# A change to a kernel

A Trainium2 kernel in Tile. Each change is traced through the code before it is run; then its result is given, and at the end why.

## The inputs

From the reference program:

~~~python
D_MODEL = 2048
BATCH = 1
SEQ = 128
DEPTH = 1
DEC_BATCH = 1
DEC_SEQ = 512
PAST_LEN = 128
GRID_W = 64
MLA_HEADS = 8
QK_NOPE = 128
QK_ROPE = 64
V_HEAD = 128
Q_LORA = 512
KV_LORA = 256
MLA_WIDTH = MLA_HEADS * V_HEAD
ROPE_AXIS_FREQS = QK_ROPE // 4
ROPE_THETA = 10000.0
Q_BLOCK = 128
RWKV_HEADS = 16
RWKV_HEAD = 64
RWKV_WIDTH = RWKV_HEADS * RWKV_HEAD
DECAY_LORA = 64
ICLR_LORA = 64
GATE_LORA = 128
MIX_WIDTH = MLA_WIDTH + RWKV_WIDTH
OFF_KV = Q_LORA
OFF_KR = OFF_KV + KV_LORA
OFF_RW = OFF_KR + QK_ROPE
RW_COLS = 3 * RWKV_WIDTH + DECAY_LORA + ICLR_LORA + GATE_LORA
IN_COLS = OFF_RW + RW_COLS
D_FF = ((8 * D_MODEL + 3 * 256 - 1) // (3 * 256)) * 256
LN_EPS = 1e-5
RMS_EPS = 1e-6
GN_EPS = 64e-5
ALPHA = (2.0 * DEPTH) ** 0.25
BETA = (8.0 * DEPTH) ** -0.25
kernel_name = "hymba_mla_rwkv7_flow_step"
F32 = jnp.float32
~~~

The reference program's inputs, by name, type and shape:

~~~text
x_prompt: float32 [1, 128, 2048]
x_sample: float32 [1, 512, 2048]
cache_ckv: float32 [1, 1, 128, 256]
cache_krope: float32 [1, 1, 128, 64]
state_wkv_fwd: float32 [1, 1, 16, 64, 64]
state_wkv_bwd: float32 [1, 1, 16, 64, 64]
c: float32 [1, 2048]
c_ctx: float32 [2048]
w_mod: float32 [1, 2048, 12288]
b_mod: float32 [1, 12288]
w_in: float32 [1, 2048, 4160]
q_norm_g: float32 [1, 512]
kv_norm_g: float32 [1, 256]
w_uq: float32 [1, 512, 1536]
w_uk: float32 [1, 256, 1024]
w_uv: float32 [1, 256, 1024]
tok_shift_mu: float32 [1, 3328]
w0_fwd: float32 [1, 1024]
w_up_fwd: float32 [1, 64, 1024]
a0_fwd: float32 [1, 1024]
a_up_fwd: float32 [1, 64, 1024]
w0_bwd: float32 [1, 1024]
w_up_bwd: float32 [1, 64, 1024]
a0_bwd: float32 [1, 1024]
a_up_bwd: float32 [1, 64, 1024]
g_up: float32 [1, 128, 1024]
k_k: float32 [1, 1024]
k_a: float32 [1, 1024]
r_k: float32 [1, 1024]
gn_g: float32 [1, 1024]
gn_b: float32 [1, 1024]
w_out: float32 [1, 2048, 2048]
ln1_g: float32 [1, 2048]
ln1_b: float32 [1, 2048]
w_ffn_gate: float32 [1, 2048, 5632]
w_ffn_up: float32 [1, 2048, 5632]
w_ffn_down: float32 [1, 5632, 2048]
ln2_g: float32 [1, 2048]
ln2_b: float32 [1, 2048]
~~~

## The kernel

This version passes the check below. Parts that the changes do not touch are left out, as marked.

~~~python
import math
from contextlib import ExitStack
import concourse.bass as bass
import concourse.tile as tile
from concourse import mybir
from concourse._compat import with_exitstack
F32 = mybir.dt.float32
F32R = mybir.dt.float32r
AF = mybir.ActivationFunctionType
ALU = mybir.AluOpType
AX = mybir.AxisListType
PSUM = bass.MemoryType.PSUM
P = 128
NS = 512
NP = 128
NT = NS + NP
HN = NT // 2
NK = NT + NP
HK = NK // 2
# ... lines 20 to 23 left out
NPAIR = 8
C = 64
# ... lines 26 to 34 left out
for _n, _w in (("bmod", 192), ("qg", 4), ("kvg", 2), ("mu", 26), ("w0", 16), ("a0", 16), ("kk", 8), ("ka", 8),
# ... lines 36 to 39 left out
CST = {}
_off = 0
for _n, _w in (("ident", 128), ("gmask", 128), ("lmask", 32), ("par", 2), ("blk", 128), ("cen", 128), ("blk2", 2), ("sel", 2),
               ("ones", 1), ("rst", 384), ("rot", 128)):
    CST[_n] = (_off, _w)
# ... lines 45 to 48 left out
N_W = 6
N_RAW = 3
GROUPS = ((0, 2), (2, 2), (4, 4), (8, 4), (12, 4))
N_PART = 3
TURN = 0.5
W_HOP = 2.4
M_HOP = 4.9
FIRST = (8.0, 7.0, 6.0)
RANK_R = 0
RANK_S = 1
RANK_W = 2
RANK_A = 3
RANK_Q = 3
RANK_M = 4
HOPS = ({"load": 3.73, "pow": 3.84, "kk": 1.18, "dec": 1.25, "prep": 1.68, "vr": 2.17, "tv": 0.36, "bk": 0.36, "gram": 1.35,
         "inv": 12.0, "d32": 1.2, "d32b": 1.92, "d64": 1.44, "d64b": 1.44, "x": 0.48, "s": 0.85, "p": 0.72,
         "bon0": 0.92, "bon": 0.36, "cen0": 0.0, "cen": 0.36, "ysq": 0.28, "pow2": 3.84, "gup0": 0.0, "gup": 0.36,
         "wm": 5.98, "ev": 1.0, "sq": 3.77},
# ... lines 67 to 77 stand in the diff
NORM0 = "GV"
NORM1 = "GV"
N_PRE = 6
DONE0 = 0
E_OFF = 1
SP_END = 12
DONE1 = 0
LAST = 6
NORM2 = "GTGV"
NORM3 = "G"
class Tensor:
    def __init__(self, eng):
        self.eng, self.now = eng, 0.0
    def matmul(self, out, lhsT, rhs, start, stop, share=1.0):
        n = 1
        for s in rhs.shape[1:]:
            n *= s
        k, m = lhsT.shape[0], lhsT.shape[-1]
        if rhs.dtype == F32R and n >= 256:
            t = n
        else:
            t = 4 * max(n, 16) * (0.25 if m <= 32 and n > 64 else 0.7 if m <= 32 else 0.8 if m <= 64 else 1.0)
        self.now += share * t / 2400.0
        self.eng.matmul(out, lhsT, rhs, start=start, stop=stop)
    def transpose(self, out, x, ident):
        self.now += 0.11
        self.eng.transpose(out, x, ident)
# ... lines 105 to 107 left out
class Jobs:
    def __init__(self, pe):
        self.pe, self.live = pe, []
    def spawn(self, gen, rank):
        job = Job(gen, rank)
        job.ready = self.pe.now
        self.live.append(job)
        return job
    def step(self):
# ... lines 117 to 121 left out
        job = min((j for j in free if j.ready <= now), key=lambda j: j.rank)
        self.pe.now = now
        try:
            w = next(job.gen)
            job.ready = w if isinstance(w, Job) else self.pe.now + w
        except StopIteration as e:
            job.done, job.result = True, e.value
            self.live.remove(job)
    def run(self, until=None):
        while self.live and not (until and until.done):
            self.step()
@with_exitstack
def step_kernel(ctx: ExitStack, tc: tile.TileContext, a: dict, o: dict, upto: int = 99, npairs: int = NPAIR, dbg=None):
    nc = tc.nc
    HOP = dict(HOPS[0])
    V, A, G, DMA = nc.vector, nc.scalar, nc.gpsimd, nc.sync
    T = Tensor(nc.tensor)
    cp = ctx.enter_context(tc.tile_pool(name="cp", bufs=1))
    sctx = ExitStack()
    sp = sctx.enter_context(tc.tile_pool(name="sp", bufs=1))
    acc_ps = sctx.enter_context(tc.tile_pool(name="accps", bufs=2, space=PSUM))
    m_ps = sctx.enter_context(tc.tile_pool(name="mps", bufs=3, space=PSUM))
    dram = ctx.enter_context(tc.tile_pool(name="dram", bufs=1, space=bass.MemoryType.DRAM))
    uid = [0]
    def nm(s):
        uid[0] += 1
        return f"{s}_{uid[0]}"
    def tile_(name, n, tag, bufs, dtype=F32):
        return sp.tile([P, n], dtype, tag=tag, name=nm(name), bufs=bufs)
    rctx = ExitStack()
    rp = rctx.enter_context(tc.tile_pool(name="rp", bufs=1))
    def rtile(name, n, tag, bufs, dtype=F32):
        return rp.tile([P, n], dtype, tag=tag, name=nm(name), bufs=bufs)
    def slot(name, dtype=F32):
        return rtile(name, NT, "s", N_S, dtype)
    def edge(name):
        return tile_(name, 644, "e", N_E)
# ... lines 159 to 162 left out
    def acc():
        return acc_ps.tile([P, 2, 512], F32, tag="acc", name=nm("acc"))
    def mps():
        return m_ps.tile([P, 512], F32, tag="m", name=nm("m"))
    def xps():
        return m_ps.tile([P, 512], F32, tag="x", name=nm("x"), bufs=1)
    vec = cp.tile([P, NV], F32, name="vec")
    DMA.dma_start(out=vec, in_=a["vecs"])
    cst = sp.tile([P, CST["rot"][0]], F32, name="cst")
    DMA.dma_start(out=cst, in_=a["consts"][:, :CST["rot"][0]])
    def vcol(name, i=0, n=1):
        return vec[:, VEC[name][0] + i: VEC[name][0] + i + n]
    def con(name):
        return cst[:, CST[name][0]: CST[name][0] + CST[name][1]]
    ident = con("ident")
# ... lines 178 to 181 left out
    def ts(eng, out, x, s1, s2=None, op0=ALU.mult, op1=ALU.add):
# ... lines 183 to 186 left out
    def stt(out, x, s, y, op0, op1):
        V.scalar_tensor_tensor(out=out, in0=x, scalar=s, in1=y, op0=op0, op1=op1)
# ... lines 189 to 194 left out
    mu_h = derived("mu_h", vcol("mu", 0, 26), 26, 0.5, 0.0)
    mu_c = derived("mu_c", vcol("mu", 0, 26), 26, -1.0, 1.0)
    w0_h = derived("w0_h", vcol("w0", 0, 16), 16, 0.5, 0.0)
    a0_h = derived("a0_h", vcol("a0", 0, 16), 16, 0.5, 0.0)
    ka_h = derived("ka_h", vcol("ka", 0, 8), 8, 0.5, 0.0)
    ka_c = derived("ka_c", vcol("ka", 0, 8), 8, -0.5, 1.0)
    def load_raw(src):
        raw = tile_("raw", 512, "raw", N_RAW)[:, :src.shape[-1]]
        DMA.dma_start(out=raw, in_=src)
        return raw
    def split_w(r):
        n = r.shape[-1]
        hi = tile_("whi", 512, "whi", N_WS, F32R)[:, :n]
# ... lines 208 to 211 left out
    def split_x(x, mk, n=NT):
        hi, lo = mk("xh", F32R), mk("xl", F32R)
        A.copy(hi[:, :n], x)
        tt(V, lo[:, :n], x, hi[:, :n].bitcast(F32), ALU.subtract)
        return hi, lo
# ... lines 217 to 223 left out
    def granule(ps, w, g, xs):
        for k in range(4):
            kt = g * 4 + k
            yield from mm3(ps, w, k * P, xs[kt], kt == 0, kt == len(xs) - 1)
    class Weights:
        def __init__(self, srcs):
            self.srcs = iter(srcs)
            self.raw, self.ahead = None, None
            self.get()
            self.get()
        def get(self):
            w, self.ahead = self.ahead, None if self.raw is None else split_w(self.raw)
            src = next(self.srcs, None)
            self.raw = None if src is None else load_raw(src)
            return w
    def big(ps, ws, xs):
        for g in range(len(xs) // 4):
            yield from granule(ps, ws.get(), g, xs)
    def tiles(srcs, n, g0=0):
        return (src[g0 + g] for src in srcs for g in range(n))
    def run(gen):
        for _ in gen:
            pass
# ... lines 247 to 251 left out
    rms_s = cp.tile([P, 10], F32, name="rms_s")
    def wmod_first(n, c0, w):
        m = 1024 // w
        held = []
        for k in range(0, KT, m):
            raw = rtile("wm", 2 * NT, "w", N_W)[:, :1024].rearrange("p (k c) -> p k c", k=m)
            DMA.dma_start(out=raw, in_=a["w_mod"][n, k: k + m, :, c0: c0 + w].rearrange("k p c -> p k c"))
            held += [raw[:, j] for j in range(m)]
            if len(held) >= 4:
                yield W_HOP
                yield from held
                held = []
    def wmod_ahead(n):
        for k in range(0, KT, 4):
            raw = hp.tile([P, 2048], F32, tag="wm4", name=nm("wm4"), bufs=1).rearrange("p (k c) -> p k c", k=4)
            DMA.dma_start(out=raw, in_=a["w_mod"][n, k: k + 4].rearrange("k p c -> p k c"))
            yield HOP["wm"]
            for j in range(4):
                yield raw[:, j]
    def wmod_chunk(n, raws, c0=0, w=512):
        ps = xps()
        kt = 0
        for raw in raws:
            if isinstance(raw, float):
                yield raw
                continue
            g = kt % 4
            T.matmul(ps[32 * g: 32 * g + 32, :w], cs[:, 2 * kt: 2 * kt + 32], raw, start=kt < 4, stop=kt >= 12)
            kt += 1
        ev = edge("ev")
        V.tensor_copy(ev[:, :w], ps[:, :w])
        yield HOP["ev"]
        p2 = xps()
        nb = w // P
        for b in range(nb):
            T.matmul(p2[:, 2 * b: 2 * b + 2], ev[:, b * P: b * P + P], con("sel"), start=True, stop=True)
        m0 = 4 * n + c0 // P
        out = mod[:, m0: m0 + nb, :].rearrange("p a b -> p (a b)")
        kind = n // 4
        if kind in (1, 4):
            stt(out, p2[:, :2 * nb], 1.0, vcol("bmod", 2 * m0, 2 * nb), ALU.add, ALU.add)
        else:
            tt(V, out, p2[:, :2 * nb], vcol("bmod", 2 * m0, 2 * nb), ALU.add)
        if kind in (2, 5):
            ts(V, out, out, 1.0 / ALPHA, 0.0)
        yield 0.5
    def mcol(kind, kt, cond):
        return mod[:, kind * 16 + kt, cond: cond + 1]
    def modulate(x, h, mk, ks, kc, kt):
# ... lines 301 to 308 stand in the diff
    G.memset(cs, 0.0)
    ctt = hp.tile([P, KT, 2], F32, name="ctt")
    act(ctt, ct, AF.Tanh, scale=0.5)
# ... lines 312 to 318 stand in the diff
    def long(name):
        return rtile(name, 2 * NT, "w", N_W)
    def token_shift(p0, p1, mi, mk=edge):
        u, t, s = mk("u"), mk("t"), mk("us")
        G.memset(u[:, 0:1], 0.0)
        G.memset(u[:, 513:514], 0.0)
        G.memset(u[:, 642:643], 0.0)
        A.copy(u[:, 1:321], p0)
        A.copy(u[:, 321:513], p1[:, :192])
        A.copy(u[:, 514:642], p1[:, 192:320])
        tt(G, t[:, :641], u[:, 0:641], u[:, 2:643], ALU.add)
        act(s[:, :641], u[:, 1:642], AF.Copy, scale=mu_c[:, mi: mi + 1])
        c = mu_h[:, mi: mi + 1]
        stt(s[:, :641], t[:, :641], c, s[:, :641], ALU.mult, ALU.add)
        return ((slice(0, 256), s[:, :256]), (slice(256, 384), s[:, 513:641]), (slice(384, NT), s[:, 256:NS]))
    h1 = []
    xw, xa, xl = (rp.tile([P, NT], F32R, name=n) for n in ("xw", "xa", "xl"))
    sg_d = dram.tile([P, NT], F32, name="sg_d")
    ps0, ps1 = acc(), acc()
    part = [slot("part") for _ in range(N_PART)]
    jobs = Jobs(T)
    order = ExitStack()
    order.enter_context(tc.manual_schedule(engines={mybir.EngineType.PE}))
    def first_mods():
        for k0, nk in GROUPS:
            n, c0 = divmod(k0 * P, 512)
            for q in (n, 4 + n):
                yield from wmod_chunk(q, wmod_first(q, c0, nk * P), c0, nk * P)
            for kt in range(k0, k0 + nk):
                x, h = slot("x"), edge("h")
                DMA.dma_start(out=x, in_=a["xT"][kt])
                h1.append(modulate(x, h, hslot, 0, 1, kt))
    done = {"pair": 0}
    stats = []
    def shifted(f, p0, p1, mk=edge):
        i, j = divmod(f - 2, 3)
        for cols, t in token_shift(p0, p1, f, mk):
            DMA.dma_start(out=rkv_d[i][j][:, cols], in_=t)
        done["pair"] = (f - 1) // 3
# ... lines 358 to 374 left out
    def first_tiles():
        fs = (0, *range(2, 2 + N_PART), 1)
        ws = Weights(a["w_in"][f, k0 // 4][:, k0 % 4 * P: (k0 % 4 + nk) * P] for k0, nk in GROUPS for f in fs)
        for k0, nk in GROUPS:
            last = k0 + nk == KT
            while len(h1) < k0 + nk:
                yield 1.0
            yield M_HOP
            for f in fs:
                w = ws.get()
                if f < 2:
                    for k in range(nk):
                        kt = k0 + k
                        yield from mm3((ps0, ps1)[f], w, k * P, h1[kt], kt == 0, kt == KT - 1)
                    if last:
                        (low_rank, gate_input)[f]()
                    continue
                t = part[f - 2]
                for hs in (slice(0, HN), slice(HN, NT)):
                    ps = mps()[:, :HN]
                    for k in range(nk):
                        xh, xl_ = h1[k0 + k]
                        for i, (ww, xx) in enumerate(((w[0], xh), (w[0], xl_), (w[1], xh))):
                            T.matmul(ps, ww[:, k * P: k * P + P], xx[:, hs], start=k + i == 0, stop=k == nk - 1 and i == 2)
                    if k0:
                        tt(V, t[:, hs], ps, t[:, hs], ALU.add)
                    else:
                        A.copy(t[:, hs], ps)
                    yield 0.0
                if last:
                    shifted(f, t[:, :HN], t[:, HN:], edge if f % 2 else long)
# ... lines 406 to 413 stand in the diff
            if f < 26:
                shifted(f, ps[:, 0, :HN], ps[:, 1, :HN])
                continue
            t = edge("ain")
            A.copy(sv(t), pv(ps))
# ... lines 419 to 424 stand in the diff
        yield HOP["sq"]
        ss = stat_cols(q, con("ones"), 1)
        s_ = rms_s[:, 0:5] if j < 4 else rms_s[:, 5:10]
        if j in (0, 4):
            V.tensor_copy(s_, ss[:, :5])
        else:
            tt(V, s_, ss[:, :5], s_, ALU.add)
        if j in (3, 5):
            ts(V, s_, s_, 1.0 / (512, 256)[j // 4], RMS_EPS)
            tt(G, s_, s_, mhalf[:, :5], ALU.pow)
    def rows(h):
        return slice(64 * h, 64 * h + 64)
    def ch(t):
        return t.rearrange("p (c t) -> p c t", t=C)
    def cc(e):
        return slice(e * C, e * C + C)
    def hrow(h):
# ... lines 442 to 450 left out
    def inverse(mab, more=0.0):
# ... lines 452 to 458 left out
        tb = rtile("it", 272, "it", 1)
# ... lines 460 to 467 left out
        stt(m3, x3[:, :, 0:16], par[0], m3, ALU.mult, ALU.add)
        t3 = tb[:, :256].rearrange("p (t s) -> p t s", s=16)
        t8, m8 = (q.rearrange("p (r x) -> p r x", r=2)[:, :, :128].rearrange("p r (t s) -> p r t s", s=16) for q in (tb, m))
        for t in range(1, 8):
            pd = rtile("ip", 512, "ip", 1)[:, :2 * t * t].rearrange("p (r j s) -> p r j s", r=2, s=t)
            tt(V, pd, t8[:, :, 0:t, 0:t].rearrange("p r s j -> p r j s"),
               m8[:, :, t, 0:t].unsqueeze(2).broadcast_to([P, 2, t, t]), ALU.mult)
            V.tensor_reduce(out=t8[:, :, t, 0:t], in_=pd, op=ALU.add, axis=AX.X)
        lo8, hi8 = slice(0, 8), slice(8, 16)
        for l, r in ((m3[:, hi8, lo8], t3[:, lo8, lo8]), (t3[:, hi8, hi8], None)):
            pd = rtile("ip", 512, "ip", 1).rearrange("p (t j s) -> p t j s", t=8, s=8)
            r = t3[:, hi8, lo8] if r is None else r
            tt(V, pd, l.unsqueeze(2).broadcast_to([P, 8, 8, 8]),
               r.rearrange("p s j -> p j s").unsqueeze(1).broadcast_to([P, 8, 8, 8]), ALU.mult)
# ... lines 482 to 491 left out
        yield HOP["inv"] + more
# ... lines 493 to 500 left out
        lm = con("lmask").unsqueeze(1).broadcast_to([P, NCH, 32])
        tt(V, h10(pm[:, :HN]), d32(lambda pr, e, b: mab[pr, e, 32 * (b % 2): 32 * (b % 2) + 32], t), lm, ALU.mult)
        yield HOP["d32"]
# ... lines 504 to 508 left out
        yield HOP["d32b"]
        f4 = ch(full)
        pm = half5("pm")
        ps = mps()
# ... lines 513 to 520 left out
        yield HOP["d64"]
# ... lines 522 to 527 left out
        yield HOP["d64b"]
        return full
    SPL = ((0, 384), (384, 256))
    def stat_cols(sq, rhs, n, bank=mps):
        ps = bank()
# ... lines 533 to 535 left out
    def spread(st, n, ps2=None):
        outs = []
        w_ = P // n
        for q, (c0, w) in enumerate(SPL):
            ps = mps() if ps2 is None else ps2[:, q, :]
            for j in range(w // P):
                c = c0 // P + j
                for e in range(n):
                    lhs = st[:, c * n + e: c * n + e + 1].broadcast_to([P, w_])
                    T.matmul(ps[w_ * e: w_ * e + w_, j * P: j * P + P], lhs, ident, start=True, stop=True)
            outs.append(ps)
        return outs
    def rpow(src, n, eps, scale, floor=False):
        st = small("st")
        if floor:
            ts(V, st[:, :n], src, eps, None, ALU.max)
        else:
            ts(V, st[:, :n], src, scale, eps)
        rt = small("rt")
        tt(G, rt[:, :n], st[:, :n], mhalf[:, :n], ALU.pow)
# ... lines 556 to 558 left out
    def turn(v, s, j):
        return v if s == j else v[..., ::-1]
    def rwkv_load(i):
        sh = {"carry": rtile("cy", 2 * C, "cy", 1)}
        raw = load_raw(a["lora"][i])
        lw = sh["lw"] = rtile("lw", 512, "lw", 1, F32R)
        A.copy(lw, raw)
        for r_, c_ in ((slice(64, 128), slice(0, 256)), (slice(0, 64), slice(256, 512))):
            tt(V, lw[r_, c_], raw[r_, c_], lw[r_, c_].bitcast(F32), ALU.subtract)
# ... lines 568 to 572 left out
        act(kk, k, AF.Square, scale=vcol("kk", i))
        yield HOP["load"] + (FIRST[0] if i == 0 else 0.0)
        ss = stat_cols(kk, con("blk2"), 2)
        rn = rpow(ss[:, :10], 10, 1e-24, 0, floor=True)
        yield HOP["pow"]
        for (c0, w), ps in zip(SPL, spread(rn, 2)):
            stt(kk[:, c0: c0 + w], k[:, c0: c0 + w], vcol("kk", i), ps[:, :w], ALU.mult, ALU.mult)
        sh["ks"] = slot("ks")
        yield HOP["kk"]
        return sh
    def rwkv_decays(i, j, sh):
        k, kk, lw, ks = (sh[n] for n in ("k", "kk", "lw", "ks"))
        ld, ta = slot("ld"), slot("ta")
        for g, sg_ in enumerate(SEG):
# ... lines 587 to 589 left out
            both = [(t, lw[:, c0 + d * P: c0 + d * P + P], x, r_, b, mps()) for t, c0, x, r_, b in
                    ((ld, 0, xw, slice(0, 64), w0_h), (ta, 256, xa, slice(64, 128), a0_h))]
            for t, w, x, r_, b, ps in both:
                T.matmul(ps[:, :w_], w, x[:, sg_], start=True, stop=False)
            for t, w, x, r_, b, ps in both:
                T.matmul(ps[:, :w_], w[r_], xl[r_, sg_], start=False, stop=True, share=0.5)
            for t, w, x, r_, b, ps in both:
                act(turn(t[:, sg_], g, j), ps[:, :w_], AF.Tanh, bias=b[:, col: col + 1], scale=0.5)
            yield 2 * HOP["dec"]
        ts(V, ld, ld, -0.5 * EXPH, -0.5 * EXPH)
        for sg_ in SEG:
            V.tensor_tensor_scan(out=ld[:, sg_], data0=con("rst")[:, :sg_.stop - sg_.start], data1=ld[:, sg_], initial=0.0,
                                 op0=ALU.mult, op1=ALU.add)
# ... lines 603 to 608 left out
        for g, sg_ in enumerate(SEG):
            stt(nb[:, sg_], ta[:, sg_], 1.0, turn(kk[:, sg_], g, j), ALU.add, ALU.mult)
        ts(V, ta, ta, ka_h[:, i: i + 1], ka_c[:, i: i + 1])
        for g, sg_ in enumerate(SEG):
            tt(V, ta[:, sg_], ta[:, sg_], turn(k[:, sg_], g, j), ALU.mult)
        for g, sg_ in enumerate(SEG):
            n_ = ks[:, sg_]
            src = turn(ta[:, sg_], g, j)
# ... lines 617 to 641 left out
    def rwkv_turned(i, j, sh, u):
# ... lines 643 to 653 left out
        for e0, n in EG:
            ps = mps()
            for e in range(n):
                T.transpose(ps[:, e * P: e * P + P], nk[:, e0 + e].rearrange("p b t -> p (b t)"), ident)
            A.copy(bk[:, e0: e0 + n].rearrange("p c b t -> p (c b t)"), ps[:, :n * P])
            yield HOP["bk"]
    def rwkv_grams(i, j, sh, u):
        nk, pr, v = u["nk"], u["pr"], sh["v"]
        sv_, zv, u["bk"] = u["sv"], u["zv"], _ = wide("sv"), wide("zv"), wide("bk")
        mab, mrb = u["mab"], u["mrb"] = ch(slot("mab")), ch(slot("mrb"))
        def values(g):
# ... lines 665 to 667 left out
            for c in range(w_ // C):
                for h in range(2):
                    T.matmul(ps[hrow(h), cc(c)], src[rows(h), cc(c)], ident[rows(h), rows(h)], start=True, stop=True)
# ... lines 671 to 673 left out
        for n_, (e0, n) in enumerate(EG):
            es = slice(e0, e0 + n)
            both = [mps(), mps()]
            for e in range(n):
                for h in range(2):
                    for b in range(2):
                        T.matmul(both[b != h][rows(b), e * P: e * P + P], nk[rows(h), e0 + e, b, :],
                                 pr[h][rows(h), e0 + e].rearrange("p b t -> p (b t)"), start=True, stop=True, share=0.33)
            pa, pb = (ps[:, :n * P].rearrange("p (c b t) -> p c b t", b=2, t=C) for ps in both)
            A.copy(mab[:, es], pa[:, :, 0, :])
            for h in range(2):
                q = rows(1 - h)
                tt(V, pr[h][q, es].rearrange("p c b t -> p c (b t)"), pb[q].rearrange("p c b t -> p c (b t)"),
                   con("gmask")[q].unsqueeze(1).broadcast_to([C, n, P]), ALU.mult)
            tt(V, mrb[:, es], pa[:, :, 1, :], con("gmask")[:, C:].unsqueeze(1).broadcast_to([P, n, C]), ALU.mult)
            if n_:
                values(n_ - 1)
            yield 2 * HOP["gram"]
    EG = ((0, 4), (4, 4), (8, 2))
    def rwkv_chain(i, j, sh, u):
# ... lines 694 to 696 left out
        if j == 0:
            sh["fs"] = rtile("fs", 2 * C, "fs", 2)
            sh["y"] = slot("y")
        y, fs = sh["y"], sh["fs"]
        def lanes(e):
            return [q + e for q in first] + ([(4, 0)[j] + e] if e < 2 else [])
        def both(t, h, e):
# ... lines 704 to 706 left out
        def place(l, e):
            if l == 2:
                return sv_[:, lanes(e)[2] + 1] if e == 0 else fs[:, cc(j)]
# ... lines 710 to 731 left out
        for e in range(4):
# ... lines 733 to 741 left out
            for h in range(2):
                rh = rows(h)
                if 0 in ls:
                    tt(G, lane2(sd, h), both(sv_, h, e), dc[rh, first[0] + e: first[1] + e + 1: gap].unsqueeze(2).broadcast_to([C, 2, C]),
                       ALU.mult)
# ... lines 747 to 750 left out
            else:
                yield HOP["x"]
# ... lines 753 to 756 left out
            A.copy(both(zv, 0, e), lane2(psg, 0))
            V.tensor_copy(both(zv, 1, e), lane2(psg, 1))
# ... lines 759 to 761 left out
            yield HOP["s"]
# ... lines 763 to 769 left out
            for h in range(2):
                rh = rows(h)
                for l in ls:
                    dst = place(l, e)
                    dst = dst[rh, h, :] if len(dst.shape) > 2 else dst[rh]
                    stt(dst, pn[rh, cc(l)], dc[rh, qs_[l]: qs_[l] + 1], sd[rh, cc(l)], ALU.mult, ALU.add)
            if e < 3:
                yield HOP["p"]
        outputs(3)
        if j == 1:
            DMA.dma_start(out=o["states"][i], in_=fs)
    HV = [slice(0, HN), slice(HN, NT)]
    def rwkv_bonus(i, sh):
        r, v, ks = (sh[n] for n in ("r", "v", "ks"))
        stt(ks, ks, vcol("rk", i), r, ALU.mult, ALU.mult)
        yield HOP["bon0"]
        for hs in HV:
            ps = mps()
            T.matmul(ps[:, :HN], con("blk"), ks[:, hs], start=True, stop=True)
            tt(V, ks[:, hs], ps[:, :HN], v[:, hs], ALU.mult)
            yield HOP["bon"]
    def rwkv_post(i, sh):
        ks, y = sh["ks"], sh["y"]
        gw = rtile("gw", P, "gw", 1)
        DMA.dma_start(out=gw, in_=a["g_up"][i])
        ysq, sg = slot("ysq"), slot("sg")
        DMA.dma_start(out=sg, in_=sg_d)
        yield HOP["cen0"]
        for hs in HV:
            ps = mps()
            T.matmul(ps[:, :HN], con("cen"), y[:, hs], start=True, stop=True)
            act(ysq[:, hs], ps[:, :HN], AF.Square)
            V.tensor_copy(y[:, hs], ps[:, :HN])
            yield HOP["cen"]
        yield HOP["ysq"]
        ss = stat_cols(ysq, con("blk2"), 2)
        rn = rpow(ss[:, :10], 10, GN_EPS, 1.0 / 64)
        yield HOP["pow2"]
        for (c0, w), ps in zip(SPL, spread(rn, 2)):
            tt(V, y[:, c0: c0 + w], y[:, c0: c0 + w], ps[:, :w], ALU.mult)
        act(y, y, AF.Identity, bias=vcol("gnb", i), scale=vcol("gng", i))
        tt(G, y, y, ks, ALU.add)
        yield HOP["gup0"]
        for hs in HV:
            ps = mps()
            T.matmul(ps[:, :HN], gw, sg[:, hs], start=True, stop=True)
            tt(V, y[:, hs], y[:, hs], ps[:, :HN], ALU.mult)
            yield HOP["gup"]
        for out, src in ((slice(0, 256), slice(0, 256)), (slice(256, NS), slice(384, NT)), (slice(NS, NT), slice(256, 384))):
            DMA.dma_start(out=mix_d[8 + i][:, out], in_=y[:, src])
    def rwkv():
        def start(i):
            while done["pair"] <= i:
                yield 1.0
            sh = yield from rwkv_load(i)
            u = yield from rwkv_decays(i, 0, sh)
            return sh, u
        def beside_first(i, sh, last):
            if last:
                yield from rwkv_post(*last)
            return sh, (yield from rwkv_decays(i, 1, sh))
        def beside_second(i, sh):
            yield from rwkv_bonus(i, sh)
            if i + 1 < npairs:
                return (yield from start(i + 1))
        sh, u = yield from start(0)
        last = None
        for i in range(npairs):
            for j in range(2):
                yield from rwkv_prep(i, j, sh, u)
                yield from rwkv_grams(i, j, sh, u)
                turned = jobs.spawn(rwkv_turned(i, j, sh, u), TURN)
                side = jobs.spawn(beside_second(i, sh) if j else beside_first(i, sh, last), RANK_S)
                u["u"] = yield from inverse(u["mab"], FIRST[2] if i + j == 0 else 0.0)
                yield turned
                yield from rwkv_chain(i, j, sh, u)
                last = (i, sh)
                yield side
                if side.result:
                    sh, u = side.result
        yield from rwkv_post(*last)
    def wmods(first):
# ... lines 852 to 885 stand in the diff
            t = mk("araw")
# ... lines 887 to 899 stand in the diff
            c = ckv[j]
            A.copy(c[:, NT:NK], c[:, NS:NT])
            DMA.dma_start(out=o["ckv"][j], in_=c[:, NT:NK])
            DMA.dma_start(out=c[:, NS:NT], in_=a["ckv_c"][:, j, :])
            hi, lo = kslot("ch", F32R), kslot("cl", F32R)
            A.copy(hi, c)
# ... lines 906 to 911 stand in the diff
        rot = ap_.tile([P, P], F32, name="rot")
        DMA.dma_start(out=rot, in_=a["consts"][:, CST["rot"][0]:])
        def rope(x):
            ps = mps()
            T.matmul(ps, rot, x[:, :NS], start=True, stop=True)
            t = aslot("rp")
# ... lines 918 to 928 stand in the diff
        krl = [kslot("krl", F32R) for _ in range(2)]
        A.copy(krh, krs)
        for h in range(2):
            G.memset(krl[h][rows(1 - h)].bitcast(F32), 0.0)
# ... lines 933 to 940 stand in the diff
            for k in range(4):
                yield from mm3(ps, w, k * P, qn[k], k == 0, k == 3)
            return ps
        def rope_part():
            ps = yield from uq()
            q = aslot("qr")
            act(sv(q), pv(ps), AF.Copy, scale=SCALE)
            yield HOP["rope"]
            rope(q)
            t = aslot("qt")
            for h in range(2):
                DMA.dma_start(out=t[rows(1 - h)], in_=q[rows(h)])
            hi = aslot("qi", F32R)
            A.copy(hi, t)
            out = [aslot("qx", F32R) for _ in range(2)]
            for h in range(2):
                A.copy(out[h][rows(h)], q[rows(h)])
# ... lines 958 to 960 left out
        def nope_part():
            ps = yield from uq()
            hi, lo = aslot("qh", F32R), aslot("ql", F32R)
            act(sv(hi), pv(ps), AF.Copy, scale=SCALE)
            stt(sv(lo), pv(ps), SCALE, sv(hi).bitcast(F32), ALU.mult, ALU.subtract)
            return hi, lo
        def keys():
            wh, wl = aw.get()
            ps = acc()
# ... lines 970 to 976 left out
            hi, lo = kslot("kh", F32R), kslot("kl", F32R)
# ... lines 978 to 980 left out
        def values_of_pair():
            wh, wl = aw.get()
            vs = [kslot("vS"), kslot("vS")]
            for c0, n in ((0, 4), (4, 2)):
                ps = acc()
                for c in range(n):
                    i = 0
                    for k in range(2):
                        ws_ = slice(256 * k, 256 * k + 256)
                        ks_ = slice((c0 + c) * P, (c0 + c) * P + P)
# ... lines 991 to 994 left out
                for h in range(2):
                    (V.tensor_copy if h else A.copy)(
                        vs[h][:, c0 * P: (c0 + n) * P].rearrange("p (q c d) -> p q c d", q=n // 2, c=2),
# ... lines 998 to 1006 left out
        def prepare(hd):
            if hd % 2 == 0:
                qx = yield from rope_part()
                vs = yield from values_of_pair()
            else:
                qx, vs = (heads[hd - 1][n] for n in ("qx", "vs"))
            q = yield from nope_part()
            k = yield from keys()
            yield HOP["sc"]
            heads[hd] = dict(q=q, qx=qx, k=k, vs=vs, vS=vs[hd % 2], out=aslot("att"))
# ... lines 1017 to 1022 left out
        def scores(hd, qb):
            ps = acc()
# ... lines 1025 to 1027 left out
            p = aslot("P")
# ... lines 1029 to 1031 left out
        def prompt_scores(hd):
            hh = heads[hd]
            ps = mps()
            product(ps[:, :2 * P], hd, slice(NS, NT), slice(NS, NK))
            ps = ps[:, P:]
            p = hh["pp"] = ap_.tile([P, 2 * P], F32, tag="pp", name=nm("pp"), bufs=1)
            rc = softmax(ps[:, :P].unsqueeze(1), p[:, :P].unsqueeze(1))
            ts(G, p[:, :P], p[:, :P], rc, 0.0)
        def prompt_turn(hd):
            p = heads[hd]["pp"]
            ps = mps()
            T.transpose(ps[:, :P], p[:, :P], ident)
            A.copy(p[:, P:2 * P], ps[:, :P])
        def prompt_values(hd):
            hh = heads[hd]
            ps = mps()
            T.matmul(ps[:, :P], hh["vS"][:, NT:NK], hh["pp"][:, P:2 * P], start=True, stop=True)
            A.copy(hh["out"][:, NS:NT], ps[:, :P])
        def turned(p):
            pt = aslot("PT")
            pp = acc()
            for h_, (c0, w) in enumerate(SPL):
                for c in range(w // P):
                    T.transpose(pp[:, h_, c * P: c * P + P], p[:, c0 + c * P: c0 + c * P + P], ident)
            for h_, (c0, w) in enumerate(SPL):
                (V.tensor_copy if h_ else A.copy)(pt[:, c0: c0 + w], pp[:, h_, :w])
            return pt
        def values(hd, qb, pt):
            hh = heads[hd]
            qs = slice(qb * P, qb * P + P)
            if qb == 0:
                hh["po"] = xps()
            for c in range(5):
                T.matmul(hh["po"][:, qs], hh["vS"][:, c * P: c * P + P], pt[:, c * P: c * P + P], start=c == 0, stop=c == 4)
            if qb == 3:
                A.copy(hh["out"][:, :NS], hh["po"])
                DMA.dma_start(out=mix_d[hd], in_=hh["out"])
        yield from prepare(0)
        ps_ = [(yield from scores(0, 0)), (yield from scores(0, 1))]
        for n in range(32):
            hd, qb = divmod(n, 4)
            yield 3.0 if n + 2 >= 32 else HOP["turn"]
            pt = turned(ps_.pop(0))
            yield 0.0
            if qb == 1 and hd < 7:
                yield from prepare(hd + 1)
            if n + 2 < 32:
                ps_.append((yield from scores(*divmod(n + 2, 4))))
            if qb < 3:
                (prompt_scores, prompt_turn, prompt_values)[qb](hd)
# ... lines 1082 to 1088 stand in the diff
    rctx.close()
    if dbg and "mix" in dbg:
        for j in range(16):
            t = edge("dbg")
            DMA.dma_start(out=t[:, :NT], in_=mix_d[j])
            DMA.dma_start(out=dbg["mix"][j], in_=t[:, :NT])
    sctx.close()
    if upto < 4:
        return
    fp = ctx.enter_context(tc.tile_pool(name="fp", bufs=1, reuse_waits="tile"))
    b_ps = ctx.enter_context(tc.tile_pool(name="bps", bufs=8, space=PSUM, reuse_waits="tile"))
    def ftile(name, n, tag, bufs, dtype=F32):
        return fp.tile([P, n], dtype, tag=tag, name=nm(name), bufs=bufs)
    def fslot(name, dtype=F32):
        return ftile(name, NT, "fs", N_F, dtype)
    def tmp(name, dtype=F32):
        return ftile(name, HN, "ev", 8, dtype)
    def bank():
        return b_ps.tile([P, 512], F32, tag="b", name=nm("b"))
    idn = fp.tile([P, P], F32, name="idn")
    DMA.dma_start(out=idn, in_=a["consts"][:, CST["ident"][0]: CST["ident"][0] + P])
# ... lines 1110 to 1146 left out
    class Quads:
        def __init__(self, gen):
            self.gen = gen(self)
            self.buf, self.beside, self.first = [], None, []
            for _ in range(N_Q - 1):
                self.push()
        def push(self):
            u = next(self.gen, None)
            if u is not None:
                self.buf.append(u)
            if self.beside:
                self.beside.step()
        def get(self):
            self.push()
            return self.buf.pop(0)
        def load(self, src):
            w = src.shape[-1]
            raw = ftile("raw", 512, "raw", N_R)[:, :w]
            DMA.dma_start(out=raw, in_=src)
            return raw
# ... lines 1167 to 1171 left out
        def plain(self, srcs):
            raw, self.first = self.first, []
            for src in srcs:
                raw.append(self.load(src))
                if len(raw) > 4:
                    yield self.split(raw.pop(0))
            for r in raw:
                yield self.split(r)
        def units(self, pairs, begun, follow):
            nxt = None
            for n, src in enumerate(pairs):
# ... lines 1183 to 1190 left out
                def ahead(k):
# ... lines 1192 to 1194 left out
                    elif follow:
                        self.first.append(self.load(follow.pop(0)))
# ... lines 1197 to 1199 left out
                for g in gs:
                    s3 = ftile("raw", 512, "raw", N_R)[:, :src.shape[-1]]
# ... lines 1202 to 1211 left out
                for g in gs:
                    yield self.split(q.pop((3, g)))
                ahead(3)
                for g in gs:
                    if n >= begun:
                        yield self.split(q[1, g])
                    tt(G, q[1, g], q[1, g], q.pop((0, g)), ALU.subtract)
                ahead(0)
                for g in gs:
                    yield self.split(q.pop((1, g)))
                ahead(1)
    def product(qs, ops, ng, m):
        npr = len(ops) // ng
        ps = bank()[:, :HN]
        for g in range(ng):
            wh, wl = qs.get()
# ... lines 1228 to 1254 left out
    def plain(qs, ops, ng, halves, out):
        npr = len(ops) // ng
        for m in range(2):
            ps = [bank()[:, :HN] for _ in halves]
            for q in range(2):
                for g in range(ng):
                    wh, wl = qs.get()
                    for k in range(npr):
                        cs_ = slice(k * P, k * P + P)
                        for t, n in zip(ps, halves):
# ... lines 1265 to 1268 left out
            for t, n in zip(ps, halves):
                out(m, n, t, None)
    def gated(kind, f, zz):
        def out(m, n, ps, u):
# ... lines 1273 to 1275 left out
            for o_, w, cnd in ((0, 192, 0), (192, 128, 1)) if n else ((0, HN, 0),):
                z = zz[m][:, n * HN + o_: n * HN + o_ + w]
                stt(z, c[:, o_: o_ + w], mcol(kind, f + m, cnd), z, ALU.mult, ALU.add)
        return out
    class Norm:
        def __init__(self, c0=0, w=NT, p=P, rooms=None):
            self.cols, self.w, self.p, self.c = slice(c0, c0 + w), w, p, None
# ... lines 1283 to 1308 left out
        def stats(self, a1, a2, eps):
            p = self.p
            m1, m2, v, rs = (ftile(n_, 8, "st", 8)[:p, :5] for n_ in ("m1", "m2", "v", "rs"))
# ... lines 1312 to 1317 left out
        def spread(self, sts):
            p = self.p
            self.mean, self.rstd = self.s1, self.s2
            for st, out in zip(sts, (self.mean, self.rstd)):
                for q0, q1 in ((0, 3), (3, 5)) if self.w > HN else ((0, 5),):
                    ps = bank()
                    for q in range(q0, q1):
                        T.matmul(ps[:, (q - q0) * p: (q - q0) * p + p], st[:, q: q + 1].broadcast_to([p, P]), idn[:p, :p],
                                 start=True, stop=True)
                    cols = slice(q0 * p, q1 * p)
                    if out is self.mean:
                        tt(V, out[:, cols], ps[:, :(q1 - q0) * p], self.c[:, cols], ALU.subtract)
                    else:
                        A.copy(out[:, cols], ps[:, :(q1 - q0) * p])
        def done(self, eps):
            self.spread(self.stats(*self.sums(), eps))
        def apply(self, z, how):
# ... lines 1335 to 1339 left out
            for c in range(0, self.w, HN):
                hs = slice(c, c + HN)
# ... lines 1342 to 1374 left out
        DMA.dma_start(out=t, in_=src)
        return t
    hg, hb = ftile("hg", 32, "hg", 1).rearrange("p (f c) -> p f c", c=2), ftile("hb", 32, "hb", 1).rearrange("p (f c) -> p f c", c=2)
    for c in range(2):
        sc, sh = mod[:, 64:80, c], mod[:, 48:64, c]
# ... lines 1380 to 1382 left out
    def hidden(f, n):
        z = z1[f]
        norms[n].apply(z, (NORM0, NORM1)[n][f % len((NORM0, NORM1)[n])])
        hs = (H1, H2)[n]
        DMA.dma_start(out=z_d[0][f][:, hs], in_=z[:, hs])
# ... lines 1388 to 1397 left out
        DMA.dma_start(out=x, in_=mix_d[j][:, (H1, H2)[n]])
# ... lines 1399 to 1401 left out
    loads.enter_context(tc.manual_schedule(engines={mybir.EngineType.SP}))
# ... lines 1403 to 1411 left out
    for n in range(2):
        if n:
            ms[0].clear()
        for f in range(KT):
# ... lines 1416 to 1422 left out
            hs = (H1, H2)[n]
# ... lines 1424 to 1479 left out
        DMA.dma_start(out=h_d[i][0], in_=p1.bitcast(F32))
# ... lines 1481 to 1492 left out
    class Fetch:
# ... lines 1494 to 1509 left out
        def operand(self, i, m):
            q, hs = {1: (0, None), 5: (1, H1), 7: (1, H2), 4: (3, H1), 6: (3, H2), 2: (5, H1), 3: (5, H2)}[m]
# ... lines 1512 to 1557 left out
    def finish(f, n):
        z, hs = z1[f], (H1, H2)[n]
        norms[n].apply(z, (NORM2, NORM3)[n][f % len((NORM2, NORM3)[n])])
        act(z[:, hs], z[:, hs], AF.Identity, bias=vcol("ln2b", f), scale=vcol("ln2g", f))
        DMA.dma_start(out=o["yT"][f][:, hs], in_=z[:, hs])
# ... lines 1563 to 1622 left out
    order = ExitStack()
    order.enter_context(tc.manual_schedule(engines={mybir.EngineType.PE}))
# ... lines 1625 to 1639 left out
def _constants():
# ... lines 1641 to 1661 left out
    rot = np.zeros((P, P))
# ... lines 1663 to 1671 left out
    cos = np.tile(np.cos(ang.astype(np.float64)).T, (4, 1))
    sin = np.tile(np.sin(ang.astype(np.float64)).T, (4, 1))
    return c, np.stack([cos, sin]).astype(np.float32)
def _layout(x):
# ... lines 1676 to 1687 left out
    q, kv, kr, rw = w[:, :512], w[:, 512:768], w[:, 768:832], w[:, 832:]
# ... lines 1689 to 1694 left out
    out["w_in"] = ftiles(np.concatenate(rw_order(rw) + [q, kv, kr, kr], 1))
# ... lines 1696 to 1732 left out
def kernel(**inputs):
# ... lines 1734 to 1748 left out
    st = got["states"].reshape(NPAIR, 2, C, 2, C).transpose(3, 0, 1, 4, 2).reshape(2, 1, 1, 16, C, C)
# ... lines 1750 to 1752 left out
~~~

## The check

Each version is built for the chip and then run in the instruction-level simulator with its race detector on. The run must end, and the outputs must be finite and agree with the reference within bounds. A version can fail by a data race, a semaphore race, a deadlock, NaN or inf, wrong values, a read of memory that it has not written, or a refusal by the build. The simulator fills memory that was never written with NaN and refuses most reads of bytes that still belong to an earlier tile. Tile gives a tile its slot at its first write; tiles of one tag take their slots in the order in which the code first writes them, while other ready work may be reordered; a deadlock over slots is found when the kernel is built.

## Change 1, to the kernel above

~~~diff
--- before.py
+++ after.py
@@ -67,11 +67,10 @@
         {"load": 3.69, "pow": 2.76, "kk": 0.42, "dec": 1.0, "prep": 3.6, "vr": 1.2, "tv": 0.85, "bk": 0.54, "gram": 1.35,
          "inv": 14.0, "d32": 1.51, "d32b": 1.96, "d64": 1.3, "d64b": 1.44, "x": 0.61, "s": 0.85, "p": 0.72,
          "bon0": 0.94, "bon": 0.36, "cen0": 0.0, "cen": 0.51, "ysq": 0.71, "pow2": 3.84, "gup0": 0.0, "gup": 0.36,
-         "rms": 2.33, "krs": 7.15, "rope": 0.6, "sc": 0.0, "turn": 0.0, "val": 0.0})
+         "rms": 2.33, "sprd": 1.0, "krs": 5.0, "rope": 0.6, "sc": 0.0, "turn": 0.0, "val": 0.0})
 N_WS = 2
-ATT_POS = 23
-N_A = 18
-N_K = 12
+N_A1, N_A2 = 10, 11
+N_K1, N_K2 = 8, 6
 N_F = 63
 N_Q = 4
 N_R = 10
@@ -301,8 +300,9 @@
         ts(V, h[:, :NS], x[:, :NS], mcol(kc, kt, 0), mcol(ks, kt, 0))
         ts(V, h[:, NS:NT], x[:, NS:NT], mcol(kc, kt, 1), mcol(ks, kt, 1))
         return split_x(h[:, :NT], mk)
-    hctx = ExitStack()
-    hp = hctx.enter_context(tc.tile_pool(name="hp", bufs=1))
+    hctx, ectx, actx = ExitStack(), ExitStack(), ExitStack()
+    hp = hctx.enter_context(tc.tile_pool(name="hp", bufs=1, side="right"))
+    ep = ectx.enter_context(tc.tile_pool(name="ep", bufs=1))
     ct = hp.tile([P, KT, 2], F32, name="ct")
     DMA.dma_start(out=ct, in_=a["cT"])
     cs = hp.tile([P, 2 * KT + 30], F32, name="cs")
@@ -312,7 +312,7 @@
     ts(V, ctt, ctt, 0.5, 0.5)
     tt(V, cs[:, :2 * KT], ctt.rearrange("p k c -> p (k c)"), ct.rearrange("p k c -> p (k c)"), ALU.mult)
     def hslot(name, dtype=F32):
-        return hp.tile([P, NT], dtype, tag="hs", name=nm(name), bufs=32)
+        return (ep if len(h1) < 8 else hp).tile([P, NT], dtype, tag="hs", name=nm(name), bufs=16)
     rkv_d = [[dram.tile([P, NT], F32, name=f"rkv{i}{j}") for j in range(3)] for i in range(npairs)]
     att_d = [dram.tile([P, NT], F32, name=f"att{j}") for j in range(7)]
     mix_d = [dram.tile([P, NT], F32, name=f"mix{j}") for j in range(16)]
@@ -406,8 +406,11 @@
                     part[f - 2] = t = None
     def main():
         yield from first_tiles()
-        fs = list(range(2 + N_PART, ATT_POS)) + list(range(26, 30)) + list(range(ATT_POS, 26)) + list(range(30, 33))
-        ws = Weights(tiles([a["w_in"][f] for f in fs], 4))
+        fs = [*range(2 + N_PART, 23), *range(26, 33), 23]
+        end = (24, 25)
+        ws = att["w"] = Weights([*tiles([a["w_in"][f] for f in fs], 4), *(a["w_in"][f, g] for g in range(4) for f in end),
+                                 *(x for i in range(4) for x in (a["w_uq"][8 + i], a["w_uv"][i], a["w_uq"][2 * i], a["w_uk"][2 * i],
+                                                                 a["w_uq"][2 * i + 1], a["w_uk"][2 * i + 1]) if upto >= 3)])
         for f in fs:
             ps = acc()
             yield from big(ps, ws, h1)
@@ -419,6 +422,14 @@
             DMA.dma_start(out=att_d[f - 26], in_=t[:, :NT])
             if f < 32:
                 stats.append(jobs.spawn(squares(f - 26, t), RANK_Q))
+        both = [acc() for _ in end]
+        for g in range(4):
+            for ps in both:
+                yield from granule(ps, ws.get(), g, h1)
+            if g == 1 and upto >= 3:
+                attend()
+        for f, ps in zip(end, both):
+            shifted(f, ps[:, 0, :HN], ps[:, 1, :HN])
     def squares(j, t):
         q = edge("q2")
         act(q[:, :NT], t[:, :NT], AF.Square)
@@ -852,34 +863,19 @@
         yield first
         for n in range(8, 24):
             yield from wmod_chunk(n, wmod_ahead(n))
-    mods = jobs.spawn(first_mods(), RANK_W)
-    if upto >= 2:
-        jobs.spawn(rwkv(), RANK_R)
-    mg = jobs.spawn(main(), RANK_M)
-    if upto >= 3:
-        wm = jobs.spawn(wmods(mods), RANK_W)
-    jobs.run(mg)
-    if upto >= 3:
-        for job in (wm, *stats):
-            jobs.run(job)
-    hctx.close()
-    if upto < 3:
-        jobs.run()
-        order.close()
-        if dbg and "rw" in dbg:
-            t = edge("dbg")
-            DMA.dma_start(out=t[:, :NT], in_=mix_d[8])
-            DMA.dma_start(out=dbg["rw"], in_=t[:, :NT])
-        rctx.close()
-        return
-    HOP.update(HOPS[1])
     SCALE = 1.0 / math.sqrt(192.0)
-    actx = ExitStack()
-    ap_ = actx.enter_context(tc.tile_pool(name="ap", bufs=1, reuse_waits="tile"))
+    att = {}
+    def attend():
+        ectx.close()
+        HOP.update(HOPS[1])
+        att["room"] = actx.enter_context(tc.tile_pool(name="ap1", bufs=1, reuse_waits="tile")), N_A1, N_K1
+        jobs.spawn(attention(), RANK_A)
     def aslot(name, dtype=F32):
-        return ap_.tile([P, NT], dtype, tag="as", name=nm(name), bufs=N_A)
+        pool, n, _ = att["room"]
+        return pool.tile([P, NT], dtype, tag="as", name=nm(name), bufs=n)
     def kslot(name, dtype=F32):
-        return ap_.tile([P, NK], dtype, tag="ak", name=nm(name), bufs=N_K)
+        pool, _, n = att["room"]
+        return pool.tile([P, NK], dtype, tag="ak", name=nm(name), bufs=n)
     def rms(j0, n, gname, mk):
         raw = []
         for j in range(n):
@@ -887,13 +883,22 @@
             DMA.dma_start(out=t[:, :NT], in_=att_d[j0 + j])
             raw.append(t)
         yield HOP["rms"]
-        pss = spread(rms_s[:, 0:5] if j0 == 0 else rms_s[:, 5:10], 1, acc())
-        for j in range(n):
-            for (c0, w), ps in zip(SPL, pss):
+        st = rms_s[:, 0:5] if j0 == 0 else rms_s[:, 5:10]
+        for c0, w in SPL:
+            ps = xps()
+            for c in range(w // P):
+                T.matmul(ps[:, c * P: c * P + P], st[:, c0 // P + c: c0 // P + c + 1].broadcast_to([P, P]), ident, start=True, stop=True)
+            for j in range(n):
                 stt(raw[j][:, c0: c0 + w], raw[j][:, c0: c0 + w], vcol(gname, j), ps[:, :w], ALU.mult, ALU.mult)
+            yield HOP["sprd"]
         return raw
     def attention():
-        qn = [split_x(t, aslot) for t in (yield from rms(0, 4, "qg", aslot))]
+        for job in stats:
+            yield job
+        raw = yield from rms(0, 4, "qg", aslot)
+        qn = []
+        while raw:
+            qn.append(split_x(raw.pop(0), aslot))
         ckv = yield from rms(4, 2, "kvg", kslot)
         cks = []
         for j in range(2):
@@ -906,6 +911,13 @@
             tt(V, lo, c, hi.bitcast(F32), ALU.subtract)
             cks.append((hi, lo))
         del ckv, c
+        krs = kslot("krs")
+        DMA.dma_start(out=krs[:, :NS], in_=att_d[6][:, :NS])
+        DMA.dma_start(out=krs[:, NS:NT], in_=a["kr_c"])
+        DMA.dma_start(out=krs[:, NT:NK], in_=att_d[6][:, NS:NT])
+        DMA.dma_start(out=o["krope"], in_=krs[0:64, NT:NK])
+        yield mg
+        ap_ = att["room"][0]
         cosn, sinn = edge("cos"), edge("sin")
         DMA.dma_start(out=cosn[:, :NS], in_=a["rope"][0])
         DMA.dma_start(out=sinn[:, :NS], in_=a["rope"][1])
@@ -918,11 +930,6 @@
             tt(V, t[:, :NS], ps, sinn[:, :NS], ALU.mult)
             tt(G, x[:, :NS], x[:, :NS], cosn[:, :NS], ALU.mult)
             tt(V, x[:, :NS], x[:, :NS], t[:, :NS], ALU.add)
-        krs = kslot("krs")
-        DMA.dma_start(out=krs[:, :NS], in_=att_d[6][:, :NS])
-        DMA.dma_start(out=krs[:, NS:NT], in_=a["kr_c"])
-        DMA.dma_start(out=krs[:, NT:NK], in_=att_d[6][:, NS:NT])
-        DMA.dma_start(out=o["krope"], in_=krs[0:64, NT:NK])
         yield HOP["krs"]
         rope(krs)
         krh = kslot("krh", F32R)
@@ -933,8 +940,7 @@
             tt(V, krl[h][rows(h)], krs[rows(h)], krh[rows(h)].bitcast(F32), ALU.subtract)
         del krs
         yield 0.0
-        aw = Weights([x for i in range(4) for x in (a["w_uq"][8 + i], a["w_uv"][i], a["w_uq"][2 * i], a["w_uk"][2 * i],
-                                                    a["w_uq"][2 * i + 1], a["w_uk"][2 * i + 1])])
+        aw = att["w"]
         def uq():
             ps = acc()
             w = aw.get()
@@ -1082,7 +1088,28 @@
             yield 1.5 if n + 2 >= 32 else HOP["val"]
             values(hd, qb, pt)
             yield 0.0
-    jobs.spawn(attention(), RANK_A)
+    mods = jobs.spawn(first_mods(), RANK_W)
+    if upto >= 2:
+        jobs.spawn(rwkv(), RANK_R)
+    mg = jobs.spawn(main(), RANK_M)
+    if upto >= 3:
+        wm = jobs.spawn(wmods(mods), RANK_W)
+    jobs.run(mg)
+    if upto >= 3:
+        jobs.run(wm)
+    hctx.close()
+    if upto >= 3:
+        att["room"] = actx.enter_context(tc.tile_pool(name="ap2", bufs=1, side="right", reuse_waits="tile")), N_A2, N_K2
+    if upto < 3:
+        ectx.close()
+        jobs.run()
+        order.close()
+        if dbg and "rw" in dbg:
+            t = edge("dbg")
+            DMA.dma_start(out=t[:, :NT], in_=mix_d[8])
+            DMA.dma_start(out=dbg["rw"], in_=t[:, :NT])
+        rctx.close()
+        return
     jobs.run()
     order.close()
     actx.close()
~~~

### Trace

1. Hunks in order.
 - HOPS[1]: gains "sprd", and "krs" becomes 5.0. These are delays only.
 - Constants: N_A=18 and N_K=12 become N_A1, N_A2 = 10, 11 and N_K1, N_K2 = 8, 6. ATT_POS goes.
 - Pools: `hp` moves to side="right", and a new pool `ep` opens on the left above `rp`.
 - `hslot`: tag "hs" takes 16 slots in `ep` while `len(h1) < 8`, then 16 in `hp`.
 - `main()`: new tile order, one `Weights` stream that also carries the attention weights, and tiles 24 and 25 run together in two `acc()` tiles. `attend()` is called after g == 1.
 - Job start moves below the definitions. `attend` closes `ep`, opens `ap1` and spawns `attention`.
 - `aslot`/`kslot` read `att["room"]`.
 - `rms`: the spread goes into `xps()` instead of `acc()`.
 - `attention`: waits on `stats`, pops `raw`, loads `krs` early, then `yield mg` and `ap_ = att["room"][0]`. `aw` becomes `att["w"]`.
 - Tail: run main, run wm, close `hp`, open `ap2` on the right, run the rest.

2. `hslot`. `modulate` calls `split_x` before `h1.append`, so tiles 0 to 7 see len(h1) = 0..7 and take 8 x 2 = 16 slots of `ep`. Tiles 8 to 15 take 16 of `hp`. Both equal bufs=16, so no slot is reused.

3. Does `ectx.close()` free tiles still to be read? `granule` for g covers kt 4g to 4g+3. At g == 1 both `ps` have consumed kt 0..7, and every other tile in `fs` has run over all 16. Groups 2 and 3 read h1[8..15], which live in `hp`. No later instruction touches `ep`. The close comes after the last reader in code, and `ap1` reuse waits on those accessors.

4. Weight order. `both` consumes for each g tile 24 then 25, and the list gives `(a["w_in"][f, g] for g in range(4) for f in end)`: the same order. The `fs` tiles are 5..22, 26..32 and 23, so with 24 and 25 every tile appears once. After that, attention takes, per pair, uq, uv, uq, uk, uq, uk. `prepare(even)` calls rope_part (uq 8+i), values (uv), nope (uq), keys (uk), and `prepare(odd)` calls nope and keys. They match. The two-ahead loads only use the raw and split tags.

5. Accumulators. `accps` has 2 slots, both held by `both` until the `shifted` calls. Does any other job need `acc()` meanwhile? `rms` now uses `xps`, and attention's next `acc` comes after `yield mg`. Visible rwkv code uses `mps`. That closes.

6. `xps` has bufs=1. `wmod_chunk` holds `ps = xps()` across yields of HOP["wm"]. If `rms` writes a new `xps` tile inside such a chunk, PE order is manual, and the rms matmul would wait for a slot released only after later PE matmuls. Is wm still live at `attend()`? wm needs about 16 x (4 x 5.98 + 3.4 + 1.5), or 460 us by its own clock. Main needs 26 x 12.8 = 333 us of PE time plus half of two tiles, stretched by rwkv and wm sharing the PE. wm outranks main, so it probably ends first. No line guards this, so it remains a possible fault and not a shown one.

7. `ap1` slots. Tag "as": 4 raw, then pairs. The peak is 4+2, 3+4, 2+6, 1+8 = 9, at most 10. Eight `qn` tiles stay. Tag "ak": 2 ckv plus 4 of `cks` is 6, and `krs` makes at most 7 of 8. After `del ckv, c` and `del krs`, 4 remain for good.

8. Which room holds the later tiles? `attention` stops at `yield mg`. `jobs.run(mg)` leaves its loop as soon as `mg.done` is true, so attention has not resumed. `jobs.run(wm)` returns at once if wm is done. Then `att["room"] = ... "ap2" ..., N_A2, N_K2` is set, and only `jobs.run()` resumes attention. Therefore `krh`, `krl`, `vS`, `kh` and `kl` all come from `ap2`, where "ak" has 6 slots. The idle slots of `ap1` cannot serve them.

9. Count "ak" in `ap2`, in first-write order for head 0:
 - `krh = kslot("krh", F32R)`: slot 1.
 - `krl = [kslot("krl", F32R) for _ in range(2)]`: slots 2, 3.
 - `values_of_pair`: `vs = [kslot("vS"), kslot("vS")]`: slots 4, 5.
 - `keys`: `hi, lo = kslot("kh", F32R), kslot("kl", F32R)`: `kh` takes slot 6 and `kl` is the seventh.
 
 Which of the six can be released before `kl` is written? `vS[0]` is read by `values(0, qb)` and `prompt_values(0)`, and `vS[1]` by head 1; both come after `scores(0, 0)`. `kh` is the key operand of the scores. `krl[0]` and `krl[1]` are the rope remainders for even and odd heads, and together they serve all eight heads. `krh` is the rounded rope key; only `krs` is deleted beside it. The lines of `product` that read it are left out, but the rope score needs its high part, and no other tile holds it.

10. Check the count against the passing version, N_K = 12. There 4 (`cks`) + 3 (`krh`, two `krl`) leave 5. Head 0 takes 2 + 2 and totals 11. At `prepare(2)` the live set is 7 + `k` of head 1 (2) + `vS[1]` = 10, and two new `vS` make exactly 12. `kh` of head 2 may wait for `scores(1, 3)`, which needs only the other `acc`, so that version moves on. Without the four `cks` the need is 8. The new room gives 6, while even head 0 needs 7.

11. Does waiting for `kl` resolve itself? The `kl` write waits for one of six tiles whose last readers are the scores or values of heads 0 or later. The PE is under manual order, and `scores(0, 0)`, the first to read `kl`, stands ahead of those readers. So `kl` waits for a release behind the PE, and the PE waits for `kl`: a cycle over slots. "as" tiles sit under another tag and cannot help.

12. If wm were still live at mg's end, `krh` and `krl` might land in `ap1` (4 + 1 + 3 = 8), and 6 in `ap2` would suffice. That route needs wm live through the start of attention, which meets the hazard of step 6 instead.

13. Space. `ap2` holds 11 x 2560 + 6 x 3072 + 512 + 1024 = 48128 bytes, against the old content of `hp`: 16 x 2560 + 8192 + about 512 = 49664. That fits. `ap1` is 50176 against `ep` 40960, so 9216 bytes more are needed on the left. N_S and N_E are left out, so the total cannot be formed.

14. Legality of the new operands. The spread matmul in `rms` uses lhsT `st` broadcast to [P, P] and `ident`, with 384 and then 256 fp32 columns in one bank. The Trainium skill limits one matmul output to a 2 KiB bank, so this is legal. `stt` has one PSUM input, also legal. `rms_s` is complete because `for job in stats: yield job` precedes it.

15. Weighing. The strongest finding is step 9: seven live tiles of tag "ak" in six slots at head 0, on every schedule where the room switches before attention resumes. Behind it stand the possible `xps` cycle of step 6, also a deadlock, and the unformed space sum of step 13. The forecast is a slot deadlock found when the kernel is built, with some doubt because the readers of `krh` are left out.

Verdict before the run: it deadlocks (chance of passing: 17 in 100).

### Result

The version deadlocked.

~~~text
DeadlockException: Deadlock detected!
Tile gw_2381_15241 (needed by I-15242, InstDMACopy from kernel.py::805) is waiting for a slot of tag 'gw' of pool 'rp' (bufs=1); all of that tag's slots are held by gw_2023_13184.
Tile whi_2084_13520 (needed by I-13522, InstTensorCopy from kernel.py::208) is waiting for a slot of tag 'whi' of pool 'sp' (bufs=2); all of that tag's slots are held by whi_2030_13203, whi_2073_13425.
Tile kl_2041_13247 (needed by I-13249, InstTensorTensor from kernel.py::180) is waiting for a slot of tag 'ak' of pool 'ap2' (bufs=6); all of that tag's slots are held by kh_2040_13246, krh_1970_12900, krl_1971_12901, krl_1972_12902, vS_1994_12991, vS_1995_12992.
Tile raw_2170_14026 (needed by I-14027, InstDMACopy from kernel.py::202) is waiting for a slot of tag 'raw' of pool 'sp' (bufs=3); all of that tag's slots are held by raw_2075_13429, raw_2086_13524, raw_2153_13950.
Tile it_2366_15193 (needed by I-15194, InstMemset from kernel.py::471) is waiting for a slot of tag 'it' of pool 'rp' (bufs=1); all of that tag's slots are held by it_2185_14171.
If the tiles on a line above must be live at the same time, raise bufs= for their tag or give some of them another tag.
  line 1771, in kernel: with tile.TileContext(nc, schedule_with_timeline_sim=True) as tc:
~~~

## Trying a fix

Step 9 found this fault: the message's `kl_2041` is the seventh `ak` tile of `ap2`, whose six slots hold `krh`, two `krl`, two `vS` and `kh`. Creating `krh` and `krl` before `yield mg` puts them into `ap1`, without enlarging either pool.

~~~diff
--- before.py
+++ after.py
@@ -917,4 +917,6 @@
         DMA.dma_start(out=krs[:, NT:NK], in_=att_d[6][:, NS:NT])
         DMA.dma_start(out=o["krope"], in_=krs[0:64, NT:NK])
+        krh = kslot("krh", F32R)
+        krl = [kslot("krl", F32R) for _ in range(2)]
         yield mg
         ap_ = att["room"][0]
@@ -933,6 +935,4 @@
         yield HOP["krs"]
         rope(krs)
-        krh = kslot("krh", F32R)
-        krl = [kslot("krl", F32R) for _ in range(2)]
         A.copy(krh, krs)
         for h in range(2):
~~~

In `ap1`, four `cks`, `krs`, `krh` and two `krl` make exactly 8 `ak` tiles. In `ap2`, head 0 needs 4; `prepare(2)` needs 5 before `kh`, which takes the sixth. The passing version had only 5 beside the seven permanent tiles. Tag `as` has 11 where that version had 10 beside `qn`. No space is added. The remaining risk is the left-side total or a later fault that the build had not reached; a pass is likely. Chance of passing: 78 in 100.

The patched version passed the check.

The pass confirms that both rooms hold their tiles under the unchanged `N_K1, N_K2 = 8, 6`, and that the left side has space; the patched version was not run on a chip. The patch cures the fault: three lasting tiles no longer count against `ap2`. It gives up no part of the change. The early start of attention and the two rooms stay. No other printed place needs the same mending.

## Why change 1 failed

Tile gives a tile its slot at its first write, but the pool is the one that `kslot` reads from `att["room"]` at the call. A tile that lives through all heads therefore counts against the room current when it is made. Before the change one pool with `N_K = 12` served every such call, so the place of the calls relative to a yield did not decide the pool. The build stops at the cycle over slots, before anything exists to run on a chip.

On a chip. The build stops while the instructions are being ordered, so no program exists and nothing reaches a chip.

The trace in hindsight. The forecast of a slot deadlock at build was right. Steps 8 and 9 decided it and hold: the room switch, then the count of "ak" tiles against `ap2`.

Step 9 leaned on left-out lines for the readers of `krh`; the message settles that it still held a slot. Step 12's route by a late wm did not occur in the failing build, but its count of 8 in `ap1` is the one that the patched version uses.

Step 6 rested on estimated clocks. The message has no wait on tag "x", and the patched version keeps `ps = xps()` in `rms` and passes, so that doubt is closed for that build only. Step 13's unformed left-side total is answered too: the patched version keeps every pool size of the change and builds.

To carry over. When a change splits one slot pool into two rooms chosen at call time, find for each long-lived tile which room is current at the call that makes it. Then count live tiles per tag in each room at every later first write, over all heads. A full room is a fault where the slot can be released only by work that itself waits for the new tile.
